# A change to a kernel

A Trainium2 kernel in raw Bass. Each change is traced through the code before it is run; then its result is given, and at the end why.

## The inputs

From the reference program:

~~~python
D_MODEL = 1024
BATCH = 1
SEQ = 256
DEPTH = 2
CHUNK = 64
LEFT_CHUNKS = 8
BAND = (LEFT_CHUNKS + 1) * CHUNK
HEAD_DIM = 64
N_HEADS_A = 8
N_HEADS_C = 8
WIDTH_A = N_HEADS_A * HEAD_DIM
WIDTH_C = N_HEADS_C * HEAD_DIM
POOL_WINDOWS = (2, 4, 8, 16)
N_POOL_GROUPS = 4
POOL_GROUP_DIM = 128
WIDTH_B = N_POOL_GROUPS * POOL_GROUP_DIM
REL_CLIP = 128
N_REL = 2 * REL_CLIP + 1
N_BRANCHES = 3
D_FF = 2816
Q_BLOCK = 128
N_MOD = 9
EPS = 1e-6
NEG_INF = -1e30
SPLIT_SIZES = (WIDTH_A, WIDTH_A, WIDTH_A, WIDTH_B, WIDTH_C, WIDTH_C, WIDTH_C, N_HEADS_C, N_BRANCHES * D_MODEL)
D_IN = sum(SPLIT_SIZES)
SPLIT_POINTS = tuple(int(p) for p in np.cumsum(SPLIT_SIZES)[:-1])
HEADS_PER_GROUP = 8
DILATION_GROUPS = ((128, 1), (512, 4), (2048, 16))
N_GROUPS = len(DILATION_GROUPS)
N_ATTN_HEADS = N_GROUPS * HEADS_PER_GROUP
QKV_WIDTH = N_ATTN_HEADS * HEAD_DIM
ATTN_OUT = HEADS_PER_GROUP * HEAD_DIM
CONV_WIDTH = D_MODEL
CONV_K = 3
NUM_BUCKETS = 32
MAX_DISTANCE = 2048
BLOCK = 128
def setup_inputs(seed=0):
    out = dict(first_inputs(seed))
    for name, value in second_inputs(seed + 1).items():
        if name != "x":
            out[name + "_2"] = value
    return out
def setup_inputs(seed=0):
    import zlib
    import numpy as np
    out = dict(_drawn_inputs(seed))
    spreads = {}
    factors = {'qk_gain': 7.405, 'pool_scale': 3.37}
    for name, (base, spread) in spreads.items():
        noise = np.random.default_rng([zlib.crc32(name.encode()), seed]).standard_normal(out[name].shape)
        drawn = base * np.exp(spread * noise) if base else spread * noise
        out[name] = __import__('jax').numpy.asarray(drawn.astype(out[name].dtype))
    for name, factor in factors.items():
        out[name] = (out[name] * factor).astype(out[name].dtype)
    return out
~~~

## The kernel

This version passes the check below. Parts that the changes do not touch are left out, as marked.

~~~python
from contextlib import ExitStack
import numpy as np
import concourse.bass as bass
from concourse import mybir
F32 = mybir.dt.float32
F32R = mybir.dt.float32r
ALU = mybir.AluOpType
ACT = mybir.ActivationFunctionType
AX_X = mybir.AxisListType.X
P = 128
D = 1024
S = 256
TT = S // P
DEPTH = 2
D_FF = 2816
HEAD = 64
# ... lines 17 to 66 left out
HEADS = {"a": 16, "b": 8}
TURNS = {"a": 1, "b": 3}
TURN_STEP, VALUE_STEP = {"a": 2, "b": 1}, {"a": 3, "b": 2}
# ... lines 70 to 76 left out
ID, UPTO, ONES, CAUSAL, CONSTS = 0, 128, 256, 384, 640
class Signal:
    def __init__(self, sem, per, start=0):
        self.sem, self.start = sem, start
        self.base = [start + sum(per[k] for k in STAGES[:s]) for s in range(len(STAGES) + 1)]
    def at(self, s, k):
        return self.base[s] + k
def build(nc, t, out):
    ctx = ExitStack()
    with ctx:
        def sb(name, shape, dt=F32):
            return ctx.enter_context(nc.sbuf_tensor(name, shape, dt))
        def ps(name, shape):
            return ctx.enter_context(nc.psum_tensor(name, shape, F32))
        def signal(name, f=0, a=0, b=0, start=0):
            return Signal(ctx.enter_context(nc.semaphore(name)), {"f": f, "a": a, "b": b}, start)
        proj_at = -(-nc.sbuf_base // 32) * 32
        proj = sb("proj", [P, 32, S])
        w_extra = nc.alloc_sbuf_tensor_at("w_extra", [P, 2, 2, 2048], F32R, offset=proj_at)
        x = sb("x", [P, TT, D])
        h = sb("h", [P, 8, 2, S], F32R)
        work = sb("work", [P, TT, D])
# ... lines 99 to 105 stand in the diff
        tok = sb("tok", [P, TT, 1536])
        temp = sb("temp", [P, 1152])
        probs_t = sb("probs_t", [P, 1152])
        bias_at = -(-nc.sbuf_base // 32) * 32
        bias_t = sb("bias_t", [P, 2, 768])
        const = sb("const", [P, CONSTS])
        params = sb("params", [P, PARAMS])
        seed = sb("seed", [P, 512])
        c_act = sb("c_act", [P, 2, 8])
        squares = sb("squares", [P, TT, 2])
        var = sb("var", [P, TT])
        root = sb("root", [P, TT])
        rstd = sb("rstd", [P, TT])
        head_sq = sb("head_sq", [P, TT, 8])
        head_root = sb("head_root", [P, TT, 8])
        head_rstd = sb("head_rstd", [P, TT, 8])
        eps = sb("eps", [P, 2])
        cum_both = nc.alloc_sbuf_tensor_at("cum_both", [P, S], F32R, offset=bias_at + 4 * S)
        f_raw = bias_t[:, 1, 2 * S:2 * S + 64].rearrange("p (k n) -> p k n", k=8)
        f_val = bias_t[0:8, 1, S:2 * S]
        f_abs = bias_t[0:8, 1, 2 * S:3 * S]
        logf = bias_t[:, 0, 2 * S:3 * S].rearrange("p (t n) -> p t n", t=TT)
# ... lines 128 to 135 left out
        y_high, y_low = y[:, :, 0, :], y[:, :, 1, :]
# ... lines 137 to 144 left out
        proj_f, temp_f, tok_f = flat(proj[:, :, :]), temp[:, :], flat(tok[:, :, :])
        bank = [ps(f"bank{i}", [P, 512]) for i in range(4)]
        acc = ps("acc", [P, 2048])
        small, stat = bank[2], bank[3]
        def acc_at(tt, half):
            return acc[:, 1024 * tt + 512 * half:1024 * tt + 512 * half + 512]
        def half_of(a, tt, half):
            return a[:, tt, 512 * half:512 * half + 512]
        def tokens(tt):
            return slice(P * tt, P * tt + P)
        def silu_at(tt, c):
            return temp[:, 512 * tt:512 * tt + c]
        def hidden_at(tt, c):
            return probs_t[:, 512 * tt:512 * tt + c]
        def gate_at(k, tt, half):
            first = 4096 + 2048 * k + 1024 * tt + 512 * half
            return proj_f[:, first:first + 512]
        def score_places(kind, m):
            if kind == "b":
                return acc[:, 1024:1408], acc[:, 0:768]
            first = 512 * (m % 2)
            return acc[:, first:first + P], acc[:, first + P:first + 3 * P]
        def logit_places(kind, m):
# ... lines 168 to 173 stand in the diff
                return bank[1][:, :]
            if STAGES[s] == "a" and p == 5:
                return bank[2][:, :]
            at = 512 * {"a": (0, 0, 1, 2, 3), "b": (0, 1, 2, 0, 1, 2)}[STAGES[s]][p]
            return acc[:, at:at + 512]
        def conv_u():
            return proj_f[:, 0:8 * (S + 2)].rearrange("p (d n) -> p d n", d=8)
        first_unit = [sum(UNITS[k] for k in STAGES[:s]) for s in range(13)]
        halves_of, unit_before, ring = [], [], []
        for s, kind in enumerate(STAGES):
            for k in range(UNITS[kind]):
                if k == 0 or (kind, k) == ("f", 1):
                    halves_of.append((w_extra[:, k, 0, :], w_extra[:, k, 1, :]))
                    unit_before.append(None)
                else:
                    slot = len(ring) % SLOTS
                    halves_of.append((w_both[:, slot, 0, :], w_both[:, slot, 1, :]))
                    unit_before.append(ring[-SLOTS] if len(ring) >= SLOTS else None)
                    ring.append(len(halves_of) - 1)
        raw_landed = [signal(f"raw_landed{i}") for i in range(RAW)]
        high_ready = signal("high_ready")
# ... lines 195 to 230 left out
        f_split = signal("f_split", 0, 2, 0)
        f_done = signal("f_done", 0, 1, 0)
        f_ready = signal("f_ready", 0, 1, 0)
        f_abs_ready = signal("f_abs_ready", 0, 1, 0)
        logf_turned = signal("logf_turned", 0, 1, 0)
        logf_ready = signal("logf_ready", 0, 1, 0)
        cum_high = signal("cum_high", 0, 1, 0)
        pick_ready = signal("pick_ready")
        step_act = signal("step_act", 0, 2, 0)
        cum_done = signal("cum_done", 0, 2, 0)
        cum_ready = signal("cum_ready", 0, 3, 0)
        copied_c = signal("copied_c", 0, 0, 4)
        conv_in = signal("conv_in", 0, 0, 4)
        conv_ready = signal("conv_ready", 0, 0, 4)
        conv_times = signal("conv_times", 0, 0, 4)
        conv_high = signal("conv_high", 0, 0, 4)
        conv_split = signal("conv_split", 0, 0, 4)
        heads = {"a": 16, "b": 8}
        scores_done = signal("scores_done", 0, 32, 16)
        logits_ready = signal("logits_ready", 0, 32, 16)
        exp_ready = signal("exp_ready", 0, 32, 16)
# ... lines 252 to 260 stand in the diff
        table_stored = signal("table_stored")
        rows_landed = signal("rows_landed")
        const_landed = signal("const_landed")
        x_landed = signal("x_landed")
        table_landed = signal("table_landed")
        first_landed = [signal(f"first_landed{i}") for i in range(4)]
        zeros_ready = signal("zeros_ready")
        params_turned = signal("params_turned")
        params_ready = signal("params_ready")
        c_ready = signal("c_ready")
        c_spread = signal("c_spread")
        first_part = signal("first_part")
        first_done = signal("first_done")
        table_ready = signal("table_ready")
        tables_stored = signal("tables_stored")
        result_ready = signal("result_ready")
        result_stored = signal("result_stored")
        ada_cols = [t["w_ada_all"].rearrange("l (k p) n -> l p k n", p=P)[i] for i in range(4)]
        cols4 = lambda a: a.rearrange("(e k p) n -> e p k n", p=P, k=4)
        cols8 = lambda a: a.rearrange("(k p) n -> p k n", p=P)
        rows2 = lambda a: a.rearrange("(c k p) n -> c p k n", p=P, k=2)
        table_store = nc.dram_tensor("table_store", (40, P, TAB), F32, kind="Internal").ap()
        table_rows = bass.AP(tensor=table_store.tensor, offset=P - 1,
                             ap=[[P * TAB, 40], [TAB - 1, P], [1, S]])
        table_groups = [bass.AP(tensor=table_store.tensor, offset=P - 1 + (20 * half + 8) * P * TAB,
# ... lines 286 to 336 left out
        for s, kind in enumerate(STAGES):
# ... lines 338 to 402 left out
        def _(act):
            activate = nc.scalar.activation
            def high(s, k):
# ... lines 406 to 410 left out
                src, landed, count = raw_of("unit", s, k, 0)
                act.wait_ge(landed, count)
                if unit_before[n] is not None:
# ... lines 414 to 421 left out
                activate(halves_of[n][0], src, ACT.Copy).then_inc(high_ready.sem, 1)
            def wait_used(s, k):
                act.wait_ge(used.sem, used.at(s, k + 1))
            def modulate(s, k):
                p = ADA_AT[STAGES[s]].get(k)
                if p is None or p >= len(ada_pairs(s)) or ada_pairs(s)[p][0] == "scale":
# ... lines 428 to 430 left out
                activate(dst[:, 512 * (p % 2):512 * (p % 2) + 512], ada_bank(s, p), ACT.Copy
                         ).then_inc(mod_ready.sem, 1)
            def square(s, tt, half):
# ... lines 434 to 437 left out
                activate(half_of(work, tt, half), half_of(x, tt, half), ACT.Square,
                         accum_out=squares[:, tt, half:half + 1]).then_inc(squares_ready.sem, 1)
            def norm(s, tt):
# ... lines 441 to 444 left out
                activate(root[:, tt:tt + 1], squares[:, tt, 1:2], ACT.Sqrt, scale=1.0 / D,
                         bias=var[:, tt:tt + 1]).then_inc(root_ready.sem, 1)
            def high_of_h(s, tt, half, merged=0):
                act.wait_ge(h_turned.sem, h_turned.at(s, merged + 2 * tt + half + 1))
                activate(h_high[:, 4 * half:4 * half + 4, tokens(tt)], fours(bank[tt + 2 * half][:, :]), ACT.Copy
# ... lines 450 to 455 left out
            def root_table():
                act.wait_ge(zeros_ready.sem, 2)
                activate(eps[:, 1:2], eps[:, 0:1], ACT.Sqrt)
# ... lines 459 to 475 left out
            def ffn(s):
                def silu(n, tt):
# ... lines 478 to 483 left out
                    activate(silu_at(tt, BLOCKS[n]), bank[tt][:, 0:BLOCKS[n]], ACT.Silu).then_inc(silu_ready.sem, 1)
                def high_of_hidden(n, tt):
# ... lines 486 to 490 left out
                    activate(y_high[:, first:first + c // P, tokens(tt)], fours(bank[2 + tt][:, 0:c]), ACT.Copy
# ... lines 492 to 505 left out
                                high_of_hidden(0, 1)
                            else:
                                high_of_hidden(n - 1, 0)
                                high_of_hidden(n - 1, 1)
                        if k == UP[n] - 1:
                            silu(n, 0)
                            silu(n, 1)
                        high(s, k + 4)
                    for k in range(UP[n], DOWN[n - 1] + (PARTS[n - 1] if n < LAST else 0)):
                        high(s, k + 4)
                        modulate(s, k)
                high_of_hidden(LAST, 0)
                high_of_hidden(LAST, 1)
                early(s)
            def evacuate(s, j, tt, table, dst, func=ACT.Copy):
                activate(dst, bank[(BANK_A if STAGES[s] == "a" else BANK_B)[j] + tt][:, :], func
                         ).then_inc(taken.sem, 1)
            def attention(s, copy_gate, gates_from):
                kind, l = STAGES[s], (s // 3) % 2
                wide, turns, count = {"a": P, "b": 3 * P}[kind], TURNS[kind], HEADS[kind]
                def bias_load(i):
                    src = table_groups[i // 4][i % 4] if kind == "b" else table_rows[l * 20 + i]
# ... lines 528 to 552 stand in the diff
                            c = 2 * (i % 2) + half
                            act.wait_ge(logits_ready.sem, logits_ready.at(s, 2 * i + half + 1))
                            activate(logits, logits, ACT.Exp, bias=neg_top[:, c:c + 1], accum_out=total[:, c:c + 1]
# ... lines 556 to 563 stand in the diff
                        if i % 4 == 0:
                            copy_gate(i // 4 - 1, 1)
                        high(s, gates_from + i // 2 - 1 + 4)
            def sigmoid(s, k):
                g = proj_f[:, 4096 + 2048 * k:6144 + 2048 * k]
                act.wait_ge(taken.sem, taken.at(s + 1, 0))
                activate(g, g, ACT.Sigmoid).then_inc(gates_ready.sem, 1)
            def end_of_mixer(s, first_out):
                for half in range(2):
                    high_of_h(s, 0, half, 4)
                high(s, first_out + 2)
                high(s, first_out + 3)
                for half in range(2):
                    high_of_h(s, 1, half, 4)
                early(s)
            def mixer_a(s):
                l = (s // 3) % 2
                u = lambda tt: tok[:, tt, 512:1024]
                def squares_of_heads(i, tt):
                    j = QK_A[i]
                    if tt == 0:
                        act.wait_ge(part_done.sem, part_done.at(s, PART_A.index(j) + 1))
# ... lines 586 to 589 left out
                    activate(temp[:, 512 * tt:512 * tt + 512], bank[BANK_A[j] + tt][:, :], ACT.Square
                             ).then_inc(head_squared.sem, 1)
                def roots_of_heads(i, tt):
                    act.wait_ge(head_summed.sem, head_summed.at(s, 2 * i + tt + 1))
                    activate(head_root[:, tt, :], head_sq[:, tt, :], ACT.Sqrt, scale=1.0 / HEAD, bias=eps[:, 0:1]
                             ).then_inc(head_rooted.sem, 1)
                def heads_out(i, tt):
# ... lines 597 to 599 left out
                    activate(proj[:, 4 * i:4 * i + 4, tokens(tt)], fours(bank[BANK_A[j] + tt][:, :]), ACT.Copy,
# ... lines 601 to 624 left out
                for k in range(4, G_A):
# ... lines 626 to 629 left out
                    if k == 6:
                        for g in range(4):
                            act.wait_ge(pool_y_done.sem, pool_y_done.at(s, 1))
                            activate(y_high[:, g, :], acc[:, 512 * g + S:512 * g + 2 * S], ACT.Copy,
# ... lines 634 to 645 left out
                    if k == 11:
                        act.wait_ge(side_landed.sem, side_landed.at(s, 48))
                        activate(f_high, f_raw, ACT.Copy).then_inc(f_split.sem, 1)
                    if k in (17, 19):
                        j = k // 2
                        for tt in range(TT):
                            block_ready(j, tt)
                            evacuate(s, j, tt, None, tok[:, tt, 1024 * (j - 8):1024 * (j - 8) + 512])
                    high(s, k + 4)
                    modulate(s, k)
                    if k == 14:
                        act.wait_ge(f_abs_ready.sem, f_abs_ready.at(s, 1))
                        activate(f_abs, f_abs, ACT.Exp, scale=-1.0).then_inc(step_act.sem, 1)
                        act.wait_ge(step_act.sem, step_act.at(s, 1))
                        activate(f_abs, f_abs, ACT.Ln, bias=1.0).then_inc(step_act.sem, 1)
                    if k == 18:
                        act.wait_ge(cum_done.sem, cum_done.at(s, 2))
                        activate(cum_both[0:104, :], acc[0:104, 0:S], ACT.Copy, scale=-1.0).then_inc(cum_high.sem, 1)
# ... lines 664 to 672 left out
            def mixer_b(s):
# ... lines 674 to 678 left out
                def copy_block(j, tt):
                    block_ready(j, tt)
                    evacuate(s, j, tt, None, tok[:, tt, 512 * (j - 2):512 * (j - 2) + 512])
# ... lines 682 to 695 left out
                for k in range(4, G_B):
# ... lines 697 to 699 left out
                    if 10 <= k < 18 and k % 2 == 0:
# ... lines 701 to 704 left out
                        activate(temp[:, 0:512], bank[(k - 10) % 4][:, :], ACT.Copy).then_inc(copied_c.sem, 1)
                    if 18 <= k < 22:
                        i = k - 18
                        act.wait_ge(conv_times.sem, conv_times.at(s, i + 1))
                        activate(y_high[:, 2 * i:2 * i + 2, :], pairs(temp[:, 512:1024]), ACT.Copy
                                 ).then_inc(conv_high.sem, 1)
                    if 26 <= k:
                        i = k - 26
                        wait_used(s, k)
                        activate(flat(proj[:, 2 * i:2 * i + 2, :]), bank[i % 4][:, :], ACT.Copy,
                                 scale=HEAD ** -0.5 if i < 6 else 1.0).then_inc(qk_ready.sem, 1)
# ... lines 716 to 740 left out
            activate(flat(c_act[:, :, :]), params[:, CVEC:CVEC + 16], ACT.Silu).then_inc(c_ready.sem, 1)
            for i in range(4):
                g = params[:, QKG + 2 * i:QKG + 2 * i + 1]
                activate(g, g, ACT.Copy, scale=HEAD ** -0.5).then_inc(c_ready.sem, 1)
            for p in range(2):
                act.wait_ge(first_done.sem, p + 1)
                activate(shift_all[:, 512 * p:512 * p + 512], bank[p][:, :], ACT.Copy).then_inc(mod_ready.sem, 1)
# ... lines 748 to 766 left out
        def _(dve):
# ... lines 768 to 774 left out
            def low(s, k):
# ... lines 776 to 781 left out
                tensor(halves_of[n][1], raw_of("unit", s, k, 0)[0], halves_of[n][0].bitcast(F32), ALU.subtract
# ... lines 783 to 790 left out
            def sum_step(s, p, k):
                name, layer, c0 = ada_pairs(s)[p]
                src, landed, count = raw_of("half", s, p, k // 4)
                if k % 4 == 0:
                    dve.wait_ge(landed, count)
# ... lines 796 to 802 left out
            def scale_ready(s, k):
                p = ADA_AT[STAGES[s]].get(k)
                if p is None or p >= len(ada_pairs(s)) or ada_pairs(s)[p][0] != "scale":
# ... lines 806 to 845 left out
            def low_of_h(s, tt, half, merged=0):
                dve.wait_ge(h_high_ready.sem, h_high_ready.at(s, merged + 2 * tt + half + 1))
                dst = slice(4 * half, 4 * half + 4)
                tensor(h_low[:, dst, tokens(tt)], fours(bank[tt + 2 * half][:, :]),
                       h_high[:, dst, tokens(tt)].bitcast(F32), ALU.subtract).then_inc(h_ready.sem, 1)
# ... lines 851 to 878 left out
            def ffn(s):
# ... lines 880 to 888 left out
                def low_of_hidden(n, tt):
# ... lines 890 to 892 left out
                    tensor(y_low[:, dst, tokens(tt)], fours(bank[2 + tt][:, 0:c]),
                           y_high[:, dst, tokens(tt)].bitcast(F32), ALU.subtract).then_inc(hidden_split.sem, 1)
# ... lines 895 to 898 left out
                low(s, 5)
                low_of_hidden(0, 0)
                product(0, 1)
                low(s, 6)
                low(s, 7)
                for n in range(1, LAST + 1):
                    for k in range(GATE[n], DOWN[n - 1] + (PARTS[n - 1] if n < LAST else 0)):
                        if k == GATE[n]:
                            if n > 1:
                                low_of_hidden(n - 1, 0)
                            low_of_hidden(n - 1, 1)
                        if k == DOWN[n - 1] - 1:
                            product(n, 0)
                            product(n, 1)
                        low(s, k + 4)
                        scale_ready(s, k)
                low_of_hidden(LAST, 0)
                low_of_hidden(LAST, 1)
                scale_ready(s, DOWN[LAST])
                early(s)
            def attention(s, gates_from):
# ... lines 920 to 930 stand in the diff
                        dve.wait_ge(turned_done.sem, turned_done.at(s, TURNS[kind] * (m - ago + 1)))
                    if not forget:
                        dve.wait_ge(bias_landed[m % 2].sem, bias_landed[m % 2].at(s, 16 * (m // 2 + 1)))
                    if kind == "a" and not forget:
                        linked(nc.vector.memset(bias_t[0:HEAD, m % 2, 192:256], NEG))
                    for half, (score, logit) in enumerate(zip(score_places(kind, m), logit_places(kind, m))):
                        c = 2 * (m % 2) + half
                        dve.wait_ge(scores_done.sem, scores_done.at(s, 2 * m + half + 1 if kind == "b" else
                                                                    2 * (m - m % 2) + 4))
                        if forget:
                            bias = causal[:, 128:256] if half == 0 else causal[:, 0:256]
                            linked(fused(out=logit, in0=score, scalar=cum_q[:, half, m - 8:m - 7], in1=bias,
                                         op0=ALU.add, op1=ALU.add))
                        else:
                            bias = grouped(bias_t[:, m % 2, 0:groups * S])
                            if half == 0:
                                bias = bias[:, :, 128:256]
                            linked(tensor(grouped(logit), grouped(score), bias, ALU.add))
                        nc.vector.tensor_reduce(neg_top[:, c:c + 1], logit, AX_X, ALU.max, negate=True
                                                ).then_inc(logits_ready.sem, 1)
                def normalize(m):
                    for half, logit in enumerate(logit_places(kind, m)):
                        c = 2 * (m % 2) + half
                        dve.wait_ge(exp_ready.sem, exp_ready.at(s, 2 * m + half + 1))
# ... lines 955 to 969 stand in the diff
                        sum_step(s, 5, i - SUM_HEAD)
                    if kind == "b" and i < count:
                        normalize(i)
            def merge(s, tt, half, group, last_unit, gates, first=False, last=False):
                acc_wait(s, 3 * group, last_unit, tt, half)
                w, g = half_of(work, tt, half), gate_at(gates, tt, half)
                if first:
                    tensor(w, acc_at(tt, half), g, ALU.mult).then_inc(acc_taken.sem, 1)
                    return
                part = temp[:, 512 * half:512 * half + 512]
                tensor(part, acc_at(tt, half), g, ALU.mult).then_inc(acc_taken.sem, 1)
                taken_before = 4 * group + 2 * tt + half
                dve.wait_ge(acc_taken.sem, acc_taken.at(s, taken_before + 1))
                add = tensor(w, w, part, ALU.add)
                if last:
                    add.then_inc(normed.sem, 1)
            def mixer_a(s):
                l = (s // 3) % 2
                def heads_in(i):
                    j = QK_A[i]
                    for tt in range(TT):
                        dve.wait_ge(head_squared.sem, head_squared.at(s, 2 * i + tt + 1))
                        nc.vector.tensor_reduce(head_sq[:, tt, :],
                                                temp[:, 512 * tt:512 * tt + 512].rearrange("p (h e) -> p h e", e=HEAD),
                                                AX_X, ALU.add).then_inc(head_summed.sem, 1)
                    for tt in range(TT):
                        dve.wait_ge(head_rooted.sem, head_rooted.at(s, 2 * i + tt + 1))
                        linked(nc.vector.reciprocal(head_rstd[:, tt, :], head_root[:, tt, :]))
                        tensor(hidden_at(tt, 512).rearrange("p (h e) -> p h e", e=HEAD),
                               bank[BANK_A[j] + tt][:, :].rearrange("p (h e) -> p h e", e=HEAD),
                               head_rstd[:, tt, :].unsqueeze(2).to_broadcast([P, 8, HEAD]), ALU.mult
# ... lines 1001 to 1005 left out
                for k in range(4, G_A):
# ... lines 1007 to 1011 left out
                    if k == 6:
                        for g in range(4):
                            dve.wait_ge(pool_high.sem, pool_high.at(s, g + 1))
                            fused(out=y_low[:, g, :], in0=acc[:, 512 * g + S:512 * g + 2 * S],
                                  scalar=params[:, POOLS + 4 * l + g:POOLS + 4 * l + g + 1],
                                  in1=y_high[:, g, :].bitcast(F32), op0=ALU.mult, op1=ALU.subtract
# ... lines 1018 to 1024 left out
                    if k == 15:
                        dve.wait_ge(step_act.sem, step_act.at(s, 2))
                        fused(out=f_val, in0=f_val, scalar=0.0, in1=f_abs, op0=ALU.min, op1=ALU.subtract
# ... lines 1028 to 1034 left out
                    if k == 19:
# ... lines 1036 to 1038 left out
                        for r in (32, 96):
                            fused(out=cum_both[r:r + 8, :], in0=acc[r:r + 8, 0:S], scalar=-1.0,
                                  in1=cum_both[r:r + 8, :].bitcast(F32), op0=ALU.mult, op1=ALU.subtract
# ... lines 1042 to 1050 left out
                    if k == 12:
                        dve.wait_ge(f_split.sem, f_split.at(s, 1))
                        tensor(f_low, f_raw, f_high.bitcast(F32), ALU.subtract).then_inc(f_split.sem, 1)
# ... lines 1054 to 1079 left out
            def mixer_b(s):
                l = (s // 3) % 2
                def conv(i):
# ... lines 1083 to 1103 left out
                    tensor(y_low[:, 2 * i:2 * i + 2, :], pairs(temp[:, 512:1024]),
                           y_high[:, 2 * i:2 * i + 2, :].bitcast(F32), ALU.subtract).then_inc(conv_split.sem, 1)
# ... lines 1106 to 1156 left out
            nc.vector.tensor_copy(probs_t[:, 0:1024].rearrange("p (k n) -> p k n", k=8),
# ... lines 1158 to 1180 left out
        def _(pe):
            mm = nc.tensor.matmul
            def triple(dst, a_h, a_l, b_h, b_l, start):
                mm(dst, a_h, b_h, start=start, stop=False, skip_group_check=True)
                mm(dst, a_h, b_l, start=False, stop=False, skip_group_check=True)
                return mm(dst, a_l, b_h, start=False, stop=True, skip_group_check=True)
# ... lines 1187 to 1213 left out
            def row_unit(s, k, tt, src, tiles, start=False, last=False, taken_before=None, halves=(0, 1)):
                wh, wl = weights(s, k, 2)
                for half in halves:
                    if taken_before is not None:
# ... lines 1218 to 1236 left out
            def ada(s, k):
                p = ADA_AT[STAGES[s]].get(k)
                if p is None or p >= len(ada_pairs(s)):
# ... lines 1240 to 1245 left out
                mm(ada_bank(s, p), ones, ada_sum[:, :], start=True, stop=True, skip_group_check=True
# ... lines 1247 to 1314 left out
            def attention(s, gate_unit):
                kind = STAGES[s]
                groups, turns, count, ago = {"a": 1, "b": GROUPS2}[kind], TURNS[kind], HEADS[kind], VALUE_STEP[kind]
                wide = P * groups
                def score(m, half):
                    forget = m >= 8
                    h_no = m % 8
                    rows_ = slice(HEAD * (h_no % 2), HEAD * (h_no % 2) + HEAD)
                    dst = score_places(kind, m)[half]
                    w = P * (1 + half)
                    for g in range(groups):
                        qt, kt = (4 * g, 12 + 4 * g) if kind == "b" else ((8, 12) if forget else (0, 4))
                        last = mm(dst[:, w * g:w * g + w], proj[rows_, qt + h_no // 2, P * half:P * half + P],
                                  proj[rows_, kt + h_no // 2, 0:w], start=True, stop=not forget,
                                  skip_group_check=True)
                    return last
                def forget_score(m, half):
                    at = slice(HEAD * (m % 2), HEAD * (m % 2) + 40)
                    w = P * (1 + half)
                    return mm(score_places(kind, m)[half][:, 0:w], pick[at, m - 8:m - 7].to_broadcast([40, P]),
                              cum_both[at, 0:w], start=False, stop=True, skip_group_check=True)
# ... lines 1336 to 1343 left out
                        return
                    if m:
                        pe.wait_ge(logits_ready.sem, logits_ready.at(s, 2 * m))
                    for half in range(2):
                        last = [score(m, half), score(m + 1, half)]
                        if m >= 8:
                            last = [forget_score(m, half), forget_score(m + 1, half)]
                        last[0].then_inc(scores_done.sem, 1)
                        last[1].then_inc(scores_done.sem, 1)
                def turn(m):
                    o = 576 * (m % 2) if kind == "a" else 0
                    for part in range(turns):
                        n = turns * m + part
                        if part < 2:
                            pe.wait_ge(probs_ready.sem, probs_ready.at(s, 2 * m + (part + 1 if kind == "b" else 2)))
                        if n >= 2:
                            pe.wait_ge(turned_ready.sem, turned_ready.at(s, n - 1))
                        for j, g3 in enumerate((part,) if kind == "b" else (0, 1, 2)):
                            for g in range(groups):
                                c = o + (P * g if g3 == 0 else wide + S * g + P * (g3 - 1))
                                d = wide * j + P * g
# ... lines 1365 to 1396 stand in the diff
                for tt in range(TT):
                    for i in range(4):
                        if tt == 0 and i == 3:
                            for half in range(2):
                                turn_h(s, 1, half, 4)
                        if i % 2 == 0:
                            pe.wait_ge(h_ready.sem, h_ready.at(s, 4 + 2 * tt + i // 2 + 1))
                        for half in range(2):
                            row_unit(s, first + i, tt, h, (2 * i, 2 * i + 1), start=i == 0, last=i == 3,
                                     taken_before=(8 if STAGES[s] == "a" else 4) if i == 0 else None, halves=(half,))
                            if (tt, i, half) == (1, 3, 0):
                                turn_next(s)
            def mixer_a(s):
                def block(j, part, tt, fresh=False, first_row=0, end=None):
                    if part == 0 and j in (6, 7, 8, 9):
                        pe.wait_ge(qk_ready.sem, qk_ready.at(s, 2 * (j - 6) + tt + 1))
                    elif part == 0 and j >= 2:
                        before = {2: 0, 3: 1, 4: 2}.get(j, j - 1)
                        pe.wait_ge(taken.sem, taken.at(s, TAKEN_A.index((before, tt)) + 1))
                    block_unit(s, 2 * j + part, tt, bank[BANK_A[j] + tt][:, :], part, 2, fresh, first_row, end)
                def turn_heads(i):
# ... lines 1418 to 1436 left out
                for k in range(4, G_A):
# ... lines 1438 to 1446 left out
                    if k == 5:
# ... lines 1448 to 1450 left out
                        for g in range(4):
                            mm(acc[:, 512 * g:512 * g + S], tok[:, 0, 512 + P * g:512 + P * g + P],
                               proj_f[:, 384 * g:384 * g + S], start=True, stop=False, skip_group_check=True)
                            last = mm(acc[:, 512 * g + P:512 * g + S], tok[:, 1, 512 + P * g:512 + P * g + P],
                                      proj_f[:, 384 * g + S:384 * g + S + P], start=False, stop=True,
                                      skip_group_check=True)
                        last.then_inc(pool_d_done.sem, 1)
                    if k == 6:
                        for g in range(4):
                            pe.wait_ge(pool_d_ready.sem, pool_d_ready.at(s, g + 1))
                            last = mm(acc[:, 512 * g + S:512 * g + 2 * S], proj_f[:, 1536 + P * g:1536 + P * g + P],
                                      proj[:, 8 + g, :], start=True, stop=True, skip_group_check=True)
# ... lines 1463 to 1476 left out
                        pe.wait_ge(f_ready.sem, f_ready.at(s, 1))
                        for tt in range(TT):
                            last = nc.tensor.transpose(acc[:, S + 8 * tt:S + 8 * tt + 8], f_val[:, tokens(tt)],
                                                       ident[0:8, 0:8])
                        last.then_inc(logf_turned.sem, 1)
                    if k == 18:
                        pe.wait_ge(logf_ready.sem, logf_ready.at(s, 1))
                        mm(acc[:, S + 32:S + 40], upto[:, 0:P], logf[:, 0, 0:8], start=True, stop=True,
                           skip_group_check=True)
                        mm(acc[:, S + 40:S + 48], upto[:, P:S], logf[:, 0, 0:8], start=True, stop=False,
                           skip_group_check=True)
                        mm(acc[:, S + 40:S + 48], upto[:, 0:P], logf[:, 1, 0:8], start=False, stop=True,
                           skip_group_check=True).then_inc(cum_done.sem, 1)
                        mm(acc[0:104, 0:S], logf[:, 0, 0:104], upto, start=True, stop=False, skip_group_check=True)
                        mm(acc[0:104, P:S], logf[:, 1, 0:104], upto[:, 0:P], start=False, stop=True,
                           skip_group_check=True).then_inc(cum_done.sem, 1)
                    ada(s, k)
                pe.wait_ge(taken.sem, taken.at(s, TAKEN_A.index((8, 1)) + 1))
                pe.wait_ge(cum_ready.sem, cum_ready.at(s, 3))
                pe.wait_ge(pick_ready.sem, 1)
                pe.wait_ge(qk_ready.sem, qk_ready.at(s, 8))
# ... lines 1498 to 1504 stand in the diff
                        row_unit(s, WA + i, tt, y, (2 * i, 2 * i + 1), start=i == 0, last=i == 1)
                ada(s, 29)
                for tt in range(TT):
                    for i in range(2):
                        row_unit(s, WC + i, tt, y, (4 + 2 * i, 5 + 2 * i), start=i == 0, last=i == 1,
                                 taken_before=4 if i == 0 else None)
                mod_wait(s, 6)
                last_rows(s, WO_A)
            def mixer_b(s):
                def block(j, part, tt, fresh=False, first_row=0, end=None):
                    if part == 0 and j in (2, 3, 4, 6):
                        before = {2: 0, 3: 1, 4: 2, 6: 5}[j]
                        pe.wait_ge(taken.sem, taken.at(s, TAKEN_B.index((before, tt)) + 1))
                    first = 2 * j if j < 5 else G_B + 2 * (j - 5)
                    block_unit(s, first + part, tt, bank[BANK_B[j] + tt][:, :], part, 2, fresh, first_row, end)
                block(0, 0, 0, True)
                block(0, 1, 0, True)
                block(1, 0, 0)
                block(1, 1, 0, False, 0, 2)
                turn_h(s, 1, 0)
                turn_h(s, 1, 1)
# ... lines 1526 to 1536 left out
                        pe.wait_ge(conv_split.sem, conv_split.at(s, i + 1))
                        if i == 0:
                            mod_wait(s, 3)
                        for tt in range(TT):
                            row_unit(s, k, tt, y, (2 * i, 2 * i + 1), start=i == 0, last=i == 3)
                    else:
                        j = k - 10 if k < WCONV else k - 14
                        if j < 4:
                            before = TAKEN_B.index((4 if j < 2 else 3, j % 2))
                            pe.wait_ge(taken.sem, taken.at(s, before + 1))
                        elif j < 12 and j % 2 == 0:
                            pe.wait_ge(copied_c.sem, copied_c.at(s, (j - 4) // 2 + 1))
                        elif j < 12:
                            pe.wait_ge(conv_in.sem, conv_in.at(s, (j - 4) // 2 + 1))
                        elif j < 16:
                            pe.wait_ge(conv_times.sem, conv_times.at(s, j - 11))
                        else:
                            pe.wait_ge(qk_ready.sem, qk_ready.at(s, j - 15))
                        channel_unit(s, k, bank[j % 4])
                    if k == 28:
                        pe.wait_ge(acc_taken.sem, acc_taken.at(s, 4))
                    ada(s, k)
# ... lines 1559 to 1565 stand in the diff
                last_rows(s, WO_B)
            pe.wait_ge(const_landed.sem, 16)
            pe.wait_ge(rows_landed.sem, 48)
            nc.tensor.transpose(acc[:, 0:PARAMS], tok_f[0:PARAMS, 2048:2048 + P], ident[0:PARAMS, 0:PARAMS]
                                ).then_inc(params_turned.sem, 1)
            pe.wait_ge(table_landed.sem, 80)
            mm(acc[0:24, 512:512 + TAB], tok_f[0:32, TAB:TAB + 24], tok_f[0:32, 2 * TAB:3 * TAB], start=True, stop=True
               ).then_inc(params_turned.sem, 1)
            pe.wait_ge(c_spread.sem, 1)
            for p in range(4):
                w = place8(first_places[p])
                if p % 2 == 0:
                    pe.wait_ge(first_part.sem, 8 * (p // 2 + 1))
                    mm(bank[p][:, :], ones, w[:, 0, :], start=True, stop=False, skip_group_check=True)
                else:
                    pe.wait_ge(first_landed[p].sem, 16)
                    for k in range(8):
                        mm(bank[p][:, :], probs_t[:, P * k:P * k + P], w[:, k, :], start=k == 0, stop=False,
                           skip_group_check=True)
                mm(bank[p][:, :], ones[0:1, :], first_bias[p // 2][:, 512 * (p % 2):512 * (p % 2) + 512], start=False, stop=True,
                   skip_group_check=True).then_inc(first_done.sem, 1)
# ... lines 1587 to 1611 left out
        for half in range(2):
# ... lines 1613 to 1615 left out
def kernel(**inputs):
# ... lines 1617 to 1621 left out
    qk_gains = np.repeat(a["qk_gain"].reshape(8, 1, HEAD), 2, axis=1)
# ... lines 1623 to 1645 left out
~~~

## The check

Each version is built for the chip and then run in the instruction-level simulator with its race detector on. The run must end, and the outputs must be finite and agree with the reference within bounds. A version can fail by a data race, a semaphore race, a deadlock, NaN or inf, wrong values, a read of memory that it has not written, or a refusal by the build. The simulator fills memory that was never written with NaN and refuses most reads of bytes that still belong to an earlier tile.

## Change 1, to the kernel above

~~~diff
--- before.py
+++ after.py
@@ -99,7 +99,9 @@
         raw = sb("raw", [P, RAW, 2048])
         w_both = sb("w_both", [P, SLOTS, 2, 2048], F32R)
         ada_sum = sb("ada_sum", [P, 512])
+        y_at = -(-nc.sbuf_base // 32) * 32
         y = sb("y", [P, 8, 2, S], F32R)
+        probs_odd = nc.alloc_sbuf_tensor_at("probs_odd", [P, 1152], F32, offset=y_at + 8 * 4 * S * 2)
         scale_all = sb("scale_all", [P, D])
         shift_all = sb("shift_all", [P, D])
         gate_all = sb("gate_all", [P, D])
@@ -168,6 +170,10 @@
             wide = {"a": P, "b": 3 * P}[kind]
             first = 576 * (m % 2) if kind == "a" else 0
             return temp[:, first:first + wide], temp[:, first + wide:first + 3 * wide]
+        def turned_place(kind, m):
+            if kind == "a":
+                return probs_t[:, 576 * (m % 2):576 * (m % 2) + 3 * P]
+            return (probs_odd if m % 2 else probs_t)[:, :]
         turned = [acc[:, 1536:1920], stat[:, 0:384]]
         def ada_bank(s, p):
             if STAGES[s] == "f":
@@ -252,9 +258,9 @@
         probs_ready = signal("probs_ready", 0, 32, 16)
         turned_done = signal("turned_done", 0, 16, 24)
         turned_ready = signal("turned_ready", 0, 16, 24)
-        out_done = signal("out_done", 0, 16, 8)
-        y_high_ready = signal("y_high_ready", 0, 16, 8)
-        y_ready = signal("y_ready", 0, 16, 8)
+        out_done = signal("out_done", 0, 8, 4)
+        y_high_ready = signal("y_high_ready", 0, 8, 4)
+        y_ready = signal("y_ready", 0, 8, 4)
         bias_landed = [signal(f"bias_landed{i}", 0, 64, 64) for i in range(2)]
         gates_ready = signal("gates_ready", 0, 2, 1)
         acc_taken = signal("acc_taken", 0, 12, 8)
@@ -528,25 +534,23 @@
                     dst = bias_t[:, i % 2, :]
                     dst = dst.rearrange("p (g n) -> p g n", g=3) if kind == "b" else dst[:, 0:S]
                     act.dma_start(dst, src).then_inc(bias_landed[i % 2].sem, 16)
-                def out_part(m):
-                    act.wait_ge(out_done.sem, out_done.at(s, m + 1))
-                    tile, r0 = m // 2, HEAD * (m % 2)
-                    activate(y_high[r0:r0 + HEAD, tile, :], small[r0:r0 + HEAD, S:2 * S], ACT.Copy
-                             ).then_inc(y_high_ready.sem, 1)
+                def out_pair(tile):
+                    act.wait_ge(out_done.sem, out_done.at(s, tile + 1))
+                    activate(y_high[:, tile, :], small[:, S:2 * S], ACT.Copy).then_inc(y_high_ready.sem, 1)
                 act.wait_ge(table_stored.sem, 160 if kind == "b" else 80 * (l + 1))
                 for i in range(2):
                     bias_load(i)
-                for i in range(count + VALUE_STEP[kind]):
-                    if kind == "b" and i >= VALUE_STEP[kind]:
-                        out_part(i - VALUE_STEP[kind])
+                for i in range(count + TURN_STEP[kind] + 1):
+                    pair_at = i - VALUE_STEP[kind] - 1
+                    if pair_at >= 0 and pair_at % 2 == 0:
+                        out_pair(pair_at // 2)
                     m = i - TURN_STEP[kind]
                     if 0 <= m < count:
-                        o = 576 * (m % 2) if kind == "a" else 0
                         for part in range(turns):
                             n = turns * m + part
                             w = 3 * wide // turns
                             act.wait_ge(turned_done.sem, turned_done.at(s, n + 1))
-                            activate(probs_t[:, o + w * part:o + w * part + w], turned[n % 2][:, 0:w], ACT.Copy
+                            activate(turned_place(kind, m)[:, w * part:w * part + w], turned[n % 2][:, 0:w], ACT.Copy
                                      ).then_inc(turned_ready.sem, 1)
                     if i < count:
                         for half, logits in enumerate(logit_places(kind, i)):
@@ -556,8 +560,6 @@
                                      ).then_inc(exp_ready.sem, 1)
                         if i + 2 < 8:
                             bias_load(i + 2)
-                    if kind == "a" and i >= VALUE_STEP[kind]:
-                        out_part(i - VALUE_STEP[kind])
                     if i % 4 == 3 and i < count:
                         copy_gate(i // 4, 0)
                     if i % 2 == 0 and 0 < i <= count:
@@ -920,11 +922,10 @@
                 kind = STAGES[s]
                 groups, ago, count, values = {"a": 1, "b": GROUPS2}[kind], TURN_STEP[kind], HEADS[kind], VALUE_STEP[kind]
                 grouped = lambda a: a.rearrange("p (g n) -> p g n", g=groups)
-                def out_part(m):
-                    tile, r0 = m // 2, HEAD * (m % 2)
-                    dve.wait_ge(y_high_ready.sem, y_high_ready.at(s, m + 1))
-                    tensor(y_low[r0:r0 + HEAD, tile, :], small[r0:r0 + HEAD, S:2 * S],
-                           y_high[r0:r0 + HEAD, tile, :].bitcast(F32), ALU.subtract).then_inc(y_ready.sem, 1)
+                def out_pair(tile):
+                    dve.wait_ge(y_high_ready.sem, y_high_ready.at(s, tile + 1))
+                    tensor(y_low[:, tile, :], small[:, S:2 * S], y_high[:, tile, :].bitcast(F32), ALU.subtract
+                           ).then_inc(y_ready.sem, 1)
                 def logits(m):
                     forget = m >= 8
                     if m >= ago:
@@ -955,15 +956,17 @@
                         linked(nc.vector.reciprocal(share[:, c:c + 1], total[:, c:c + 1]))
                         nc.vector.tensor_scalar(logit, logit, share[:, c:c + 1], None, ALU.mult
                                                 ).then_inc(probs_ready.sem, 1)
-                for i in range(count + values):
-                    if kind == "b" and i >= values:
-                        out_part(i - values)
+                for i in range(count + ago + 1):
+                    pair_at = i - values - 1
+                    pair = pair_at // 2 if pair_at >= 0 and pair_at % 2 == 0 else None
+                    if kind == "b" and pair is not None:
+                        out_pair(pair)
                     if i < count:
                         logits(i)
                     if kind == "a" and 1 <= i <= count:
                         normalize(i - 1)
-                    if kind == "a" and i >= values:
-                        out_part(i - values)
+                    if kind == "a" and pair is not None:
+                        out_pair(pair)
                     if i % 2 and 3 <= i <= count + 1:
                         low(s, gates_from + (i - 1) // 2 + 3)
                     if kind == "a" and SUM_HEAD <= i < SUM_HEAD + 8:
@@ -1365,32 +1368,33 @@
                                 last = nc.tensor.transpose(turned[n % 2][:, d:d + P], temp[:, c:c + P], ident)
                         last.then_inc(turned_done.sem, 1)
                 def values(m):
-                    o = 576 * (m % 2) if kind == "a" else 0
                     if m:
-                        pe.wait_ge(y_ready.sem, y_ready.at(s, m))
-                    pe.wait_ge(turned_ready.sem, turned_ready.at(s, turns * (m + 1)))
+                        pe.wait_ge(y_ready.sem, y_ready.at(s, m // 2))
+                    pe.wait_ge(turned_ready.sem, turned_ready.at(s, turns * (m + 2)))
                     base = 1024 if m >= 8 else 0
                     for half in range(2):
                         parts = [(0, 0)] if half == 0 else [(0, 1), (1, 2)]
                         todo = [(g, kt, g3) for kt, g3 in parts for g in range(groups)]
                         for j, (g, kt, g3) in enumerate(todo):
-                            c = (512 * g if kind == "b" else base) + P * (m % 8 // 2)
-                            p0 = o + wide * g3 + P * g
-                            last = mm(small[:, S + P * half:S + P * half + P], tok[:, kt, c:c + P],
-                                      probs_t[:, p0:p0 + P], start=j == 0, stop=j == len(todo) - 1,
-                                      skip_group_check=True)
+                            for head in (m, m + 1):
+                                r0 = HEAD * (head % 2)
+                                c = (512 * g if kind == "b" else base) + P * (m % 8 // 2) + r0
+                                p0 = wide * g3 + P * g
+                                last = mm(small[r0:r0 + HEAD, S + P * half:S + P * half + P], tok[:, kt, c:c + HEAD],
+                                          turned_place(kind, head)[:, p0:p0 + P], start=j == 0,
+                                          stop=j == len(todo) - 1, skip_group_check=True)
                     last.then_inc(out_done.sem, 1)
                 for i in range(count + ago):
                     if kind == "a" and 2 <= i < count + 2:
                         turn(i - 2)
                     if i < count:
                         scores(i)
-                    if i >= ago:
-                        values(i - ago)
                     if kind == "b" and 1 <= i <= count:
                         turn(i - 1)
                     if i < count:
                         gate_unit(i // 4, i // 2 % 2, i % 2)
+                    if i >= ago and (i - ago) % 2 == 0:
+                        values(i - ago)
             def last_rows(s, first):
                 for half in range(2):
                     turn_h(s, 0, half, 4)
@@ -1498,7 +1502,7 @@
                 pe.wait_ge(taken.sem, taken.at(s, TAKEN_A.index((9, 1)) + 1))
                 mod_wait(s, 5)
                 attention(s, lambda q, part, tt: block(10 + q, part, tt))
-                pe.wait_ge(y_ready.sem, y_ready.at(s, 16))
+                pe.wait_ge(y_ready.sem, y_ready.at(s, 8))
                 mod_wait(s, 5)
                 for tt in range(TT):
                     for i in range(2):
@@ -1559,7 +1563,7 @@
                 pe.wait_ge(qk_ready.sem, qk_ready.at(s, 12))
                 mod_wait(s, 6)
                 attention(s, lambda q, part, tt: block(5 + q, part, tt))
-                pe.wait_ge(y_ready.sem, y_ready.at(s, 8))
+                pe.wait_ge(y_ready.sem, y_ready.at(s, 4))
                 for tt in range(TT):
                     for i in range(2):
                         row_unit(s, WATTN + i, tt, y, (2 * i, 2 * i + 1), start=i == 0, last=i == 1)
~~~

### Trace

1. The hunks, in order.
   - Allocation: `y_at` is taken before `y`. `probs_odd` [P,1152] F32 is placed at `y_at + 8 * 4 * S * 2`. `scale_all` and `shift_all` follow.
   - `turned_place`: kind a gives 384-column slots at 0 and 576 of `probs_t`; kind b alternates `probs_t` and `probs_odd`.
   - Signals: `out_done`, `y_high_ready` and `y_ready` go to 8 per a stage and 4 per b stage.
   - ACT: `out_pair` covers 128 partitions, the loop bound becomes `count + TURN_STEP + 1`, and the turned copies use `turned_place`.
   - DVE: `out_pair` and a new loop bound.
   - PE: `values` handles two heads, writing partitions 0:64 and 64:128 of `small`, and moves to the end of the iteration, when `i - ago` is even.
   - Final `y_ready` waits: 8 in mixer_a, 4 in mixer_b.

2. Semaphore totals. `values(m)` runs for m = 0, 2, ..., count-2, which is 8 increments for a (count 16) and 4 for b (count 8). ACT in a: i runs 0..18 and `pair_at = i - 4` is even at 0, 2, ..., 14, giving tiles 0..7. ACT in b: i runs 0..9 and `pair_at = i - 3` gives 0, 2, 4, 6, so tiles 0..3. DVE has the same bounds, since its `ago` is `TURN_STEP` and its `values` is `VALUE_STEP`. All counts agree with the signals and with the final waits.

3. Can kind a deadlock? PE i=3: `turn(1)`, `scores(3)`, gate unit, `values(0)`, which waits `turned_ready` 2. ACT copies head 1 at i=3, because m = i - 2, before it reaches `out_pair(0)` at i=4. PE i=5: `values(2)` waits `y_ready` 1. DVE issues that at i=4 after `logits(4)`, whose inputs are `turn(2)` and `scores(4)` from PE i=4. PE does not need `values(2)` for those. Last: `values(14)` at i=17 waits `turned_ready` 16, and ACT copies head 15 at i=17. No cycle is visible.

4. Can kind b deadlock? PE i=2: `turn(1)`, gate, `values(0)` waiting for 3*2 = 6 copies. ACT copies head 1 at i=2, and `out_pair(0)` comes at i=3. PE i=4: `values(2)` waits for 12 copies (head 3, ACT i=4) and `y_ready` 1 (DVE i=3). Last: `values(6)` at i=8 waits for 24, and ACT copies head 7 at i=8. The gate unit now precedes `values`; its taken waits rest on `copy_gate`, whose ACT position comes after turned copies and exps already fed by that PE iteration. The cycle question closes for the printed lines.

5. Reuse of the turned slots. In a, head m+2 overwrites the slot of head m. The ACT copy waits for `turned_done` of m+2, whose transposes PE issues at i = m+4, after `values(m)` at i = m+3. The Trainium skill states that MATMULs start and complete in program order, so the reads are finished. In b, turn(m+2) is issued at i = m+3, after `values(m)` at i = m+2. Closed by the `turned_done` wait.

6. PSUM groups in `small`. Head m writes partitions 0:64 (quadrants 0 and 1) and head m+1 writes 64:128 (quadrants 2 and 3). Per the Trainium skill's PSUM page, `start` clears bits only over the bank and the quadrants written. So interleaved heads do not clear one another, and the `start` of half 1 comes after half 0 of that same head is complete. Operands: stationary `tok[:, kt, c:c + HEAD]` is 128x64, moving is 128x128, and the output starts at 0 or 64, a legal column tile. The next pair waits `y_ready.at(s, m // 2)`, which follows the DVE read, itself behind the ACT read. Clean.

7. Pair tiles in `y`. `y_high[:, tile, :]` and `y_low[:, tile, :]` take all 128 partitions of `small[:, S:2 * S]`; even heads lie in 0:64 and odd heads in 64:128, as before. ACT and DVE each have one PSUM input. Fine.

8. Where does `probs_odd` lie? `y` is [P, 8, 2, S] at 4 bytes: 8*2*256*4 = 16384 bytes per partition. The offset is 8*4*256*2 = 16384. So `probs_odd` begins at the byte after `y`, not inside it. It is 1152*4 = 4608 bytes long. The next stack allocation is `scale_all` [P, 1024], 4096 bytes from y_at + 16384, and then `shift_all`. Hence `probs_odd` covers all of `scale_all` and the first 512 bytes (128 columns) of `shift_all`. Could `alloc_sbuf_tensor_at` move the stack base past it? The other uses, `w_extra` over `proj` and `cum_both` inside `bias_t`, both lie on existing memory, so they do not decide this. The fixed-address call reads as an overlay that reserves nothing.

9. Is `scale_all` live during attention b? Line `mod_wait(s, 6)` stands just before `attention` in mixer_b. The six ada positions of kind b, `(0, 1, 2, 0, 1, 2)`, are run by `ada(s, k)` in the loop before it. So the modulation values, the "scale" pairs written by `scale_ready` and the shift pairs written by `modulate`, are in place before attention. They belong to the next norm, as this stage's own `h` was already turned at its start. The exact destination lines are left out, but the six counts and the single-buffered names agree.

10. Following the bytes. In attention b, heads 1, 3, 5 and 7 make ACT write 3 parts of w = 384 columns: 1152 floats of transposed probabilities over `scale_all` columns 0..1023 and `shift_all` columns 0..127. No printed line rewrites them between attention and the following norm. That norm then multiplies by softmax weights in [0, 1] instead of the scale, for every token and channel.

11. Race or wrong values? The DVE scale write reaches PE through `mod_wait`, then ACT through `turned_done`, so the overwrite is ordered after it. The later DVE read follows ACT through `turned_ready`, `values`, `out_done` and `y_high_ready`. The accesses are ordered, and every value is finite and written. No NaN source is evident.

12. Weighing. Synchronisation, counts and PSUM groups close. The certain fault is the `probs_odd` placement at the end of `y`, on live modulation data on every schedule. The remaining doubt is whether the fixed-address allocation reserves its bytes. Expected: the run ends with finite but wrong outputs.

Verdict before the run: it gives wrong values (chance of passing: 12 in 100).

### Result

The version read memory that it had not written, or went out of bounds.

~~~text
RuntimeError: Attempt to read data for sbuf tensor scale_all (id: 16) accessed memory that's potentially conflicting with
  - probs_odd_50 (line 104, 
~~~

## Trying a fix

Steps 8 and 10 found this fault: the message pairs a read of `scale_all` with `probs_odd_50`, placed at `y_at + 16384`, past `y`. The message is cut after "line 104". Tiles 4 to 7 of `y`, from byte 8192, are free during attention b.

~~~diff
--- before.py
+++ after.py
@@ -102,5 +102,5 @@
         y_at = -(-nc.sbuf_base // 32) * 32
         y = sb("y", [P, 8, 2, S], F32R)
-        probs_odd = nc.alloc_sbuf_tensor_at("probs_odd", [P, 1152], F32, offset=y_at + 8 * 4 * S * 2)
+        probs_odd = nc.alloc_sbuf_tensor_at("probs_odd", [P, 1152], F32, offset=y_at + 4 * 4 * S * 2)
         scale_all = sb("scale_all", [P, D])
         shift_all = sb("shift_all", [P, D])
~~~

`probs_odd` now takes bytes 8192 to 12800 of the 16384 in `y`. Attention b writes only tiles 0 to 3, and the convolution's matmuls on tiles 4 to 7 precede `turn(1)` on PE. Later writers of `y` follow the last `y_ready`. The space total does not grow. The risk is an unprinted use of those tiles, or a fault in the pairing that the stop hid; both look small. Chance of passing: 88 in 100.

The patched version passed the check.

The patch cures the fault: `probs_odd` stays a separate place for odd heads, now inside `y`, and no wait or order is added. The pass confirms that the pairing in both stages ran without a second fault. That no left-out line uses tiles 4 to 6 during attention b was inferred in the try, and the check found no conflict there. The patch gives up no part of the change. The patched version was not run on a chip.

## Why change 1 failed

A tensor at a fixed offset reserves no bytes of its own, so the `sb(...)` calls after it can receive the same ones; it is safe only over bytes whose earlier contents nobody still needs when it is written, and which nobody else writes until the last read of what it wrote. The overlap follows from the allocation lines and the check confirmed it. Before the change, kind b kept every head in `probs_t`, which has its own bytes. A chip would probably be harmed too (not run): probabilities would replace scale values that, as step 9 infers, are still to be read.

The trace in hindsight. Steps 8 to 10 found the real place with right numbers. The forecast failed in step 11, which closed with "every value is finite and written" and treated an ordered overwrite as leaving only a wrong result. It never tested the read against the check's own statement that the simulator refuses a read of bytes that still belong to an earlier tile. That refusal stops the run before any output can be compared, so step 12 ranked a later consequence first.

Step 8 reasoned that the fixed-address call "reads as an overlay that reserves nothing", and the run bears it out. The semaphore counts of step 2, the trips of steps 3 to 5 and the quadrant argument of step 6 hold on recount. The patched version moves only the offset, so it keeps all of those lines, and it passed.

To carry over. When a tensor is placed at a fixed offset beside stack allocations, add up its byte range against its host and the next names. If its writes land on bytes of a live tensor that are later read under that tensor's own name without being rewritten through it first, expect this simulator to refuse the read before wrong values can be compared.
